# A change to a kernel

A Trainium2 kernel in Tile. Each change is traced through the code before it is run; then its result is given, and at the end why.

## The inputs

From the reference program:

~~~python
D_MODEL = 1024
BATCH = 1
SEQ = 512
DEPTH = 2
GRID_W = 64
CTX_LEN = 256
N_BRANCH = 4
BRANCH_W = 512
RW_HEADS = 8
RW_HEAD = 64
RW_C = RW_HEADS * RW_HEAD
RW_DECAY_LORA = 64
RW_ICLR_LORA = 64
RW_GN_EPS = 64e-5
RW_SHIFT_W = 3 * RW_C + RW_DECAY_LORA + RW_ICLR_LORA
CONV_CH = 512
CONV_K = 31
CONV_LN_EPS = 1e-5
WA_HEADS = 8
WA_KV_HEADS = 2
WA_HEAD = 64
WA_GROUP = WA_HEADS // WA_KV_HEADS
WINDOW = 128
BLOCK = 128
WA_SCALE = WA_HEAD ** -0.5
MLA_HEADS = 8
MLA_Q_RANK = 256
MLA_KV_RANK = 128
MLA_NOPE = 64
MLA_ROPE = 32
MLA_V = 64
MLA_SCALE = (MLA_NOPE + MLA_ROPE) ** -0.5
ROPE_BASE = 10000.0
NORM_EPS = 1e-6
IN_SPLITS = (
    ("rw", RW_SHIFT_W),
    ("cv_glu", 2 * CONV_CH),
    ("wa_q", WA_HEADS * WA_HEAD),
    ("wa_k", WA_KV_HEADS * WA_HEAD),
    ("wa_v", WA_KV_HEADS * WA_HEAD),
    ("mla_dq", MLA_Q_RANK),
    ("mla_dkv", MLA_KV_RANK),
    ("mla_kr", MLA_ROPE),
    ("z", N_BRANCH * BRANCH_W),
    ("gate", N_BRANCH * D_MODEL),
)
~~~

The reference program's inputs, by name, type and shape:

~~~text
x: float32 [1, 512, 1024]
c: float32 [1, 1024]
ctx: float32 [1, 256, 1024]
c_ctx: float32 [1024]
norm_w: float32 [2, 1024]
ada_w: float32 [2, 1024, 3072]
ada_b: float32 [2, 3072]
w_in: float32 [2, 1024, 10016]
rwkv_mu: float32 [2, 1664]
rwkv_w0: float32 [2, 2, 512]
rwkv_w_up: float32 [2, 2, 64, 512]
rwkv_a0: float32 [2, 2, 512]
rwkv_a_up: float32 [2, 2, 64, 512]
rwkv_k_k: float32 [2, 512]
rwkv_k_a: float32 [2, 512]
rwkv_r_k: float32 [2, 8, 64]
rwkv_gn_w: float32 [2, 512]
rwkv_gn_b: float32 [2, 512]
conv_w: float32 [2, 31, 512]
conv_b: float32 [2, 512]
conv_ln_w: float32 [2, 512]
conv_ln_b: float32 [2, 512]
attn_sink: float32 [2, 8]
mla_q_norm: float32 [2, 256]
mla_q_up: float32 [2, 256, 768]
mla_kv_norm: float32 [2, 128]
mla_kv_up: float32 [2, 128, 1024]
w_branch: float32 [2, 4, 512, 1024]
w_out: float32 [2, 1024, 1024]
final_norm_w: float32 [1024]
~~~

## The kernel

This version passes the check below. Parts that the changes do not touch are left out, as marked.

~~~python
import math
from contextlib import ExitStack
import numpy as np
import concourse.bass as bass
import concourse.tile as tile
from concourse import mybir
F32 = mybir.dt.float32
F32R = mybir.dt.float32r
BF16 = mybir.dt.bfloat16
AF = mybir.ActivationFunctionType
ALU = mybir.AluOpType
AX = mybir.AxisListType
PSUM = bass.MemoryType.PSUM
DRAM = bass.MemoryType.DRAM
D = 1024
KT = 8
TC, TX = 256, 512
TT_ = TC + TX
NL = 2
SEG_C, SEG_X = (0, TC), (TC, TT_)
C0 = math.exp(-0.5)
NCH = TT_ // 64
NCC = TC // 64
GT, GC, NG = 256, 4, 3
HALVES = [32 * h + 16 * m + j for m in range(2) for h in range(2) for j in range(16)]
TILES = {}
def _tile_columns():
    cols = []
    def add(name, lst):
        TILES[name] = len(cols)
        cols.append(list(lst) + [-1] * (128 - len(lst)))
# ... lines 32 to 63 left out
def branch_rows(b, i):
    if b == 2:
        return list(range(64 * i, 64 * i + 64)) + list(range(64 * (4 + i), 64 * (4 + i) + 64))
    return list(range(128 * i, 128 * i + 128))
COLS = _tile_columns()
NT = len(COLS)
PAR = {}
def _par_layout():
    off = 0
    for name, n in (("nw", 8), ("adab", 24), ("mu", 13), ("w0", 8), ("a0", 8), ("kk", 4), ("ka", 4),
                    ("rk", 4), ("gnw", 4), ("gnb", 4), ("cb", 4), ("clw", 4), ("clb", 4), ("qn", 2),
                    ("kvn", 1), ("sink", 8), ("cw", 124), ("fnw", 8)):
        PAR[name] = (off, n)
        off += n
    return off
NPAR = _par_layout()
CST = {}
def _constants():
# ... lines 82 to 84 left out
    def add(name, a):
        nonlocal off
        CST[name] = (off, a.shape[1])
        parts.append(a.astype(f))
        off += a.shape[1]
# ... lines 90 to 93 left out
    add("mask", np.tile(np.concatenate([strict, incl], 1), (2, 1)))
    add("blk", np.kron(np.eye(2), np.ones((64, 64))))
    add("ones", np.ones((128, 128)))
    add("scan", np.tile((np.arange(GT) % 64 != 0).astype(f)[None], (128, 1)))
    add("sel", (np.arange(128)[:, None] % 32 == np.arange(2)[None, :]).astype(f))
    return np.concatenate(parts, 1)
CONST = _constants()
NCONST = CONST.shape[1]
def _rope_tables():
# ... lines 103 to 105 left out
    def tab(q4):
        freqs = (np.float32(10000.0) ** (-np.arange(q4, dtype=f) / f(q4))).astype(f)
        cos, sin = np.zeros((4 * q4, TX), f), np.zeros((4 * q4, TX), f)
        for h in range(2):
            ang = pos[h][None, :] * freqs[:, None]
            for m in range(2):
                rows = slice(2 * q4 * h + q4 * m, 2 * q4 * h + q4 * (m + 1))
                cos[rows] = np.cos(ang)
                sin[rows] = np.sin(ang) * (-1 if m == 0 else 1)
        return cos, sin
# ... lines 116 to 121 left out
    return np.concatenate([np.tile(c, (2, 1)), np.tile(s, (2, 1)), m, lo, hi], 1).astype(f)
ROPE = _rope_tables()
def pack(inp):
    f = np.float32
    A = {k: np.asarray(v) for k, v in inp.items()}
# ... lines 127 to 143 left out
    out["w_up"] = np.tile(up.reshape(NL, 4, 64, 512), (1, 1, 2, 1))
# ... lines 145 to 150 left out
    def put(name, a):
        o, n = PAR[name]
        par[:, :, o:o + n] = a.reshape(NL, n, 128).transpose(0, 2, 1)
# ... lines 154 to 168 left out
class Net:
    def __init__(self, es, tc, a, out, taps=None):
        self.es, self.tc, self.nc, self.a, self.out = es, tc, tc.nc, a, out
        self.taps = taps or {}
        self.uid = 0
        nc = self.nc
        self.cp = es.enter_context(tc.tile_pool(name="const", bufs=1))
        self.hp = es.enter_context(tc.tile_pool(name="hx", bufs=KT))
        self.wp = es.enter_context(tc.tile_pool(name="w", bufs=2))
        self.ps = es.enter_context(tc.tile_pool(name="ps", bufs=1, space=PSUM))
        self.dr = es.enter_context(tc.tile_pool(name="dr", bufs=1, space=DRAM))
        self.cst = self.cp.tile([128, NCONST], F32, name="cst")
        nc.sync.dma_start(self.cst, a["cst"])
    def n(self, s):
        self.uid += 1
        return f"{s}_{self.uid}"
    def c(self, name):
        o, n = CST[name]
        return self.cst[:, o:o + n]
    def pm(self, name, i=0, n=1):
        o, _ = PAR[name]
        return self.par[:, o + i:o + i + n]
    def pd(self, n=512):
        return self.ps.tile([128, n], F32, tag="d", name=self.n("d"), bufs=2)
    def pD(self, n):
        return self.psum("D", [128, 512], 4)[:, :n]
    def psum(self, tag, shape, bufs):
        return self.pp.tile(shape, F32, tag=tag, name=self.n(tag), bufs=bufs)
    def pA(self, shape):
        return self.psum("A", shape, 3)
    def pB(self, shape):
        return self.psum("B", shape, 1)
    def pE(self, shape):
        return self.psum("E", shape, 1)
    def pS(self):
        return self.psum("S", [128, 1024], 2)
    def pT(self, shape):
        return self.psum("T", shape, 1)
    def tap(self, name, ap):
        if name in self.taps:
            self.nc.sync.dma_start(self.taps[name], ap)
    def split_w(self, src, n=1024, pool=None, bufs=3, raws=None):
# ... lines 211 to 213 left out
        for o in range(0, n, 512):
            raw = (raws or self.wp).tile([128, 512], F32, tag="raw", name=self.n("raw"), bufs=3)
            hi = pool.tile([128, 512], F32R, tag="wh", name=self.n("wh"), bufs=bufs)
            lo = pool.tile([128, 512], F32R, tag="wl", name=self.n("wl"), bufs=bufs)
# ... lines 218 to 223 left out
    def mm3(self, ps, wh, wl, xh, xl, first, last):
        mm = self.nc.tensor.matmul
        mm(ps, lhsT=wh, rhs=xh, start=first, stop=False)
        mm(ps, lhsT=wh, rhs=xl, start=False, stop=False)
        mm(ps, lhsT=wl, rhs=xh, start=False, stop=last)
    def dense(self, w, xs, segs, psum=None):
        outs = []
        nk = len(xs)
        for s0, s1 in segs:
            ps = (psum or self.pd)(s1 - s0)
            outs.append(ps)
            for h, (wh, wl) in enumerate(w):
                for i in range(4):
                    k, c = 4 * h + i, slice(128 * i, 128 * i + 128)
                    self.mm3(ps, wh[:, c], wl[:, c], xs[k][0][:, s0:s1], xs[k][1][:, s0:s1], k == 0, k == nk - 1)
        return outs
    def proj(self, l, name, segs):
        if (name, segs) in self.begun:
            return self.begun.pop((name, segs))
        return self.dense(self.split_w(self.a["w_in"][l, TILES[name]]), self.hx, segs)
    def begin(self, l, pool):
        names = ("wa", "k0", "v0")
        self.urgent = BP[l]
        ws = [self.split_w(self.a["w_in"][l, TILES[nm]], pool=pool, bufs=6, raws=pool if l else None) for nm in names]
        self.urgent = 0
        for seg in (SEG_C, SEG_X):
            for nm, w in zip(names, ws):
                psum = None if seg == SEG_X and nm != "wa" else self.pD
                self.begun[nm, (seg,)] = self.dense(w, self.hx, (seg,), psum)
    def silu_c(self, xp):
        nc, cp = self.nc, self.cp
        cT = xp.tile([128, 16], F32, name="cT")
        nc.sync.dma_start(cT, self.a["cT"])
        th = xp.tile([128, 16], F32, name="cth")
        nc.scalar.activation(th, cT, AF.Tanh, scale=0.5)
        nc.vector.tensor_scalar(out=th, in0=th, scalar1=0.5, scalar2=0.5, op0=ALU.mult, op1=ALU.add)
        self.sc = cp.tile([128, KT, 32], F32, name="silc")
        nc.vector.memset(self.sc, 0.0)
        nc.vector.tensor_tensor(out=self.sc[:, :, 0:2], in0=cT.rearrange("p (k j) -> p k j", j=2),
                                in1=th.rearrange("p (k j) -> p k j", j=2), op=ALU.mult)
    def ada(self, pool, bufs, psum, l, fts, mod, par):
        nc = self.nc
        m = min(2, len(fts))
        for g in range(0, len(fts), m):
            bank = psum([128, 130 * m])
            ps, pm = bank[:, :128 * m], bank[:, 128 * m:]
            for x, ft in enumerate(fts[g:g + m]):
                for h in range(2):
                    raw = pool.tile([128, 512], F32, tag="araw", name=self.n("ada"), bufs=bufs)
# ... lines 273 to 276 left out
            s = pool.tile([128, 128 * m], F32, tag="adas", name=self.n("adas"), bufs=min(bufs, 2))
# ... lines 278 to 284 left out
    def ada_later(self, pool, mods):
# ... lines 286 to 288 left out
        def load(i):
            raws.append(pool.tile([128, 512], F32, tag="araw", name=self.n("ada"), bufs=ARAW))
            nc.sync.dma_start(raws[-1], self.a["ada_slim"][i])
# ... lines 292 to 294 left out
        for g in range(0, len(fts), 2):
            s = pool.tile([128, 256], F32, tag="adas", name=self.n("adas"), bufs=1)
# ... lines 297 to 315 left out
    def layer_params(self, l):
        nc, cp = self.nc, self.cp
        par = cp.tile([128, NPAR], F32, tag="par", name=f"par{l}", bufs=2)
        nc.sync.dma_start(par, self.a["par"][l])
        mod = cp.tile([128, 24, 2], F32, tag="mod", name=f"mod{l}", bufs=2)
        return par, mod
    def derived(self):
        nc = self.nc
        d = self.cp.tile([128, 64], F32, tag="dpar", name=self.n("dpar"), bufs=1)
# ... lines 325 to 334 left out
    def rstd(self, out, ps, scale, eps):
        nc = self.nc
        nc.vector.tensor_scalar(out=out, in0=ps, scalar1=scale, scalar2=eps, op0=ALU.mult, op1=ALU.add)
        nc.scalar.activation(out, out, AF.Sqrt)
        for i in range(0, out.shape[-1], 128):
            nc.vector.reciprocal(out[:, i:i + 128], out[:, i:i + 128])
    def norm_mod(self, pool, j, xt, sums):
        nc = self.nc
        if j == 0:
            self.modA = self.cp.tile([128, KT, 2], F32, tag="modA", name=self.n("modA"), bufs=1)
            self.hx = [(self.hp.tile([128, TT_], F32R, tag="hxh", name=self.n("hxh")),
                        self.hp.tile([128, TT_], F32R, tag="hxl", name=self.n("hxl"))) for k in range(KT)]
        A = self.modA
        s0, s1 = (SEG_C, SEG_X)[j]
        n = s1 - s0
        rs = pool.tile([128, n], F32, tag=f"rs{j}", name=self.n("rs"), bufs=1)
        self.rstd(rs, sums, 1.0 / D, 1e-6)
        for k in range(KT):
# ... lines 353 to 358 left out
            t = pool.tile([128, n], F32, tag=f"hxt{j}", name=self.n("hxt"), bufs=3)
# ... lines 360 to 362 left out
            nc.vector.scalar_tensor_tensor(out=lo[:, s0:s1], in0=t, scalar=sh,
                                           in1=hi[:, s0:s1].bitcast(F32), op0=ALU.add, op1=ALU.subtract)
    def shift_mix(self, rp, ps, m, o):
        nc = self.nc
        n = o.shape[-1]
        f = rp.tile([128, TX + 2], F32, tag="f", name=self.n("f"), bufs=FB)
        nc.gpsimd.memset(f[:, 0:n + 2:n + 1], 0.0)
        nc.scalar.copy(f[:, 1:1 + n], ps)
        nc.vector.tensor_tensor(out=o, in0=f[:, 0:n], in1=f[:, 2:2 + n], op=ALU.add)
        nc.scalar.activation(f[:, 1:1 + n], f[:, 1:1 + n], AF.Identity, scale=self.dp["mu1"][:, m:m + 1])
        nc.vector.scalar_tensor_tensor(out=o, in0=o, scalar=self.dp["muh"][:, m:m + 1],
                                       in1=f[:, 1:1 + n], op0=ALU.mult, op1=ALU.add)
    def rwkv(self, l, rp):
# ... lines 376 to 378 left out
        both = (SEG_C, SEG_X)
        early = (("f", TX + 2, FB), ("stg", TX, STG), ("cu", TX + 30, 1), ("cacc", TX, 1))
        for tag, n, bufs in (("KB", 1024, 4), ("KR", 1024, 4), ("v2", 512, 4), ("KBt", 512, 2), ("VU", 512, 2),
                             ("X0", 256, 2), ("Xc", 128, 2), ("M", 128, 3), ("MD", 128, 2), ("o0", 256, 1),
                             ("o1", 512, 1), ("gsq", 256, 1), ("gb", 256, 1)) + (early if l else ()) + (("G", 1024, 7),):
            rp.tile([128, n], F32, tag=tag, name=self.n(tag), bufs=bufs)
        self.TM = rp.tile([128, 2 * NCH, 64], F32, tag="TM", name=self.n("TM"), bufs=1)
        right = ExitStack()
        self.rq = rq = right.enter_context(self.tc.tile_pool(name=f"q{l}", bufs=1, side="right", reuse_waits="tile"))
        for tag, n, bufs in (("wup", 512, 1), ("wul", 256, 1), ("r", GT, RB), ("tmp", GT, 4), ("kk", GT, 1),
                             ("th", GT, 1), ("kd", GT, 2), ("big", 1024, 3)):
            rq.tile([128, n], F32, tag=tag, name=self.n(tag), bufs=bufs)
        wa = self.dr.tile([2, 128, TT_], F32, name=self.n("wa"))
        self.rkv = {}
        def lora(segs):
            for ps, (s0, s1) in zip(self.proj(l, "wa", segs), segs):
                both = rp.tile([128, 2, TX], F32, tag="KB", name=self.n("wab"), bufs=4)
                x, hi = both[:, 0, :s1 - s0], both[:, 1, :s1 - s0]
                self.shift_mix(rp, ps, 12, x)
                nc.scalar.activation(x[0:64], x[0:64], AF.Tanh)
                nc.scalar.copy(hi.bitcast(F32R), x)
                nc.vector.tensor_tensor(out=x.bitcast(F32R), in0=x, in1=hi, op=ALU.subtract)
                nc.scalar.dma_start(wa[0, 0:64, s0:s1], hi[0:64])
                nc.scalar.dma_start(wa[0, 64:128, s0:s1], x[0:64])
                nc.scalar.dma_start(wa[1, 0:64, s0:s1], x[64:128])
                nc.scalar.dma_start(wa[1, 64:128, s0:s1], hi[64:128])
        units = self.side_units(l, rp)
        def fill(n):
            for _ in range(min(n, len(units))):
                units.pop(0)()
        for segs in ((SEG_C,), (SEG_X,)):
            lora(segs)
            self.rwkv_proj(l, rp, 0, "kv", segs)
        if not self.last:
            self.rwkv_proj(l, rp, 0, "r", both)
# ... lines 414 to 423 left out
        for p in range(4):
# ... lines 425 to 443 left out
            self.rwkv_post(rp, p, st)
            if p == 3:
                self.window_rope()
            if p < 2:
# ... lines 448 to 451 left out
    def rwkv_proj(self, l, rp, p, names="kvr", segs=(SEG_C, SEG_X)):
        nc = self.nc
        for nm in names:
            sg = (SEG_X,) if self.last and nm == "r" else segs
            if (nm, p) not in self.rkv:
                self.rkv[nm, p] = self.dr.tile([128, TT_], F32, tag=f"{nm}mix", name=self.n(f"{nm}mix"), bufs=4)
            for ps, (s0, s1) in zip(self.proj(l, f"{nm}{p}", sg), sg):
                t = self.stage(rp, s1 - s0)
                self.shift_mix(rp, ps, 4 * "rkv".index(nm) + p, t)
                nc.sync.dma_start(self.rkv[nm, p][:, s0:s1], t)
    def stage(self, rp, n):
        return rp.tile([128, TX], F32, tag="stg", name=self.n("stg"), bufs=STG)[:, :n]
    def rwkv_state(self, l, rp, p):
        nc = self.nc
        st = {"p": p, "KB": {}, "KR": {}, "v2": {}, "M": None, "o": {}, "c": None}
        st["wup"] = self.rq.tile([128, 2, 2, 128], F32R, tag="wup", name=self.n("wup"), bufs=1)
        st["wul"] = self.rq.tile([128, 2, 128], F32R, tag="wul", name=self.n("wul"), bufs=1)
        for x in range(2):
            raw = self.rq.tile([128, 256], F32, tag="tmp", name=self.n("wraw"), bufs=4)
            hi, rows = st["wup"][:, x].rearrange("p d c -> p (d c)"), slice(64 * x, 64 * x + 64)
            nc.sync.dma_start(raw, self.a["w_up"][l, p][:, 256 * x:256 * x + 256])
            nc.scalar.copy(hi, raw)
            nc.vector.tensor_tensor(out=st["wul"][rows].rearrange("p d c -> p (d c)"), in0=raw[rows],
                                    in1=hi[rows].bitcast(F32), op=ALU.subtract)
        st["Dl"] = rp.tile([128, 2, NCH], F32, tag="Dl", name=self.n("Dl"), bufs=2)
        st["bon"] = self.dr.tile([128, TT_], F32, tag="bon", name=self.n("bon"), bufs=2)
        return st
    def rwkv_prep(self, rp, g, wa, st):
# ... lines 480 to 484 left out
        for x in ((0,) if g == 0 else (1, 2) if g == 1 else ()):
            st["KB"][x] = rp.tile([128, 2, GC, 2, 64], F32, tag="KB", name=self.n("KB"), bufs=4)
            st["KR"][x] = rp.tile([128, GC, 2, 2, 64], F32, tag="KR", name=self.n("KR"), bufs=4)
            st["v2"][x] = rp.tile([128, GC, 2, 64], F32, tag="v2", name=self.n("v2"), bufs=4)
        dest = (g, (0, 2, 1)[g])
        ch = lambda ap: ap.rearrange("p (c t) -> p c t", t=64)
        T = lambda nm, tag="tmp", bufs=4: self.rq.tile([128, GT], F32, tag=tag, name=self.n(nm), bufs=bufs)
        V, S, P = nc.vector, nc.scalar, nc.gpsimd
# ... lines 493 to 495 left out
        big = self.rq.tile([128, 4, GT], F32, tag="big", name=self.n("kvx"), bufs=3)
# ... lines 497 to 502 left out
        def lora(ps, x, d):
            rows = slice(64 * x, 64 * x + 64)
            nc.tensor.matmul(ps, lhsT=st["wup"][:, x, d], rhs=xl[:, x].bitcast(F32R), start=True, stop=False)
            nc.tensor.matmul(ps, lhsT=st["wul"][rows, d], rhs=xl[rows, x].bitcast(F32R), start=False, stop=True)
        nc.gpsimd.tensor_copy(st["v2"][dest[0]][:, :, 1, :], ch(v))
        S.copy(st["v2"][dest[1]][:, :, 0, :], ch(v)[:, ::-1, ::-1])
        sq = T("sq")
        S.activation(sq, k, AF.Square, scale=col("kk", p))
        ps = self.pE([128, n])
        nc.tensor.matmul(ps, lhsT=self.c("blk"), rhs=sq, start=True, stop=True)
        kk = T("kk", "kk", 1)
        V.tensor_scalar(out=kk, in0=ps, scalar1=1e-24, scalar2=None, op0=ALU.max)
        V.reciprocal(kk, kk)
        V.scalar_tensor_tensor(out=kk, in0=k, scalar=col("kk", p), in1=kk, op0=ALU.mult, op1=ALU.mult)
        kds = []
        for d in range(2):
# ... lines 519 to 535 left out
            L = T("L")
            V.tensor_tensor_scan(out=L, data0=self.c("scan"), data1=lw, initial=0.0, op0=ALU.mult, op1=ALU.add)
            E = self.rq.tile([128, GC, 65], F32, tag="E", name=self.n("E"), bufs=1)
# ... lines 539 to 559 left out
    def rwkv_gram(self, rp, st):
# ... lines 561 to 563 left out
        for c in range(0, NCH, 2):
            x, cl = c // GC, c % GC
            KB, KR = st["KB"][x], st["KR"][x]
            w = 64 if (self.last and x == 0) else 128
            G = rp.tile([128, 2, 2, 2, 128], F32, tag="G", name=self.n("G"), bufs=NCH // 2 + 1)
# ... lines 569 to 582 left out
    def rwkv_inverse(self, rp, st):
        nc = self.nc
        V, S, P = nc.vector, nc.scalar, nc.gpsimd
        Gs = st["G"]
        nb = 2 * NCH
        T = lambda nm: self.rq.tile([128, 32, 32], F32, tag="big", name=self.n(nm), bufs=3)
        AT, B, X = T("AT"), T("B"), T("X")
# ... lines 590 to 597 left out
        V.transpose(out=flat(B), in_=flat(AT))
        P.memset(X, 0.0)
        P.memset(flat(X)[:, ::33], 1.0)
        tmp = self.rq.tile([128, 256], F32, tag="Xt", name=self.n("Xt"), bufs=1)
# ... lines 602 to 607 left out
        U, TA = T("U"), T("TA")
        V.transpose(out=TA.rearrange("p q s -> p s q"), in_=X)
        V.transpose(out=U.rearrange("p q t -> p t q"), in_=X.rearrange("p s t -> p t s"))
        return U, TA
    def rwkv_factors(self, st, U, TA):
        nc = self.nc
        S, P = nc.scalar, nc.gpsimd
        TM, nb = self.TM, 2 * NCH
        Y = self.rq.tile([128, 32, 32], F32, tag="big", name=self.n("Y"), bufs=3)
# ... lines 617 to 644 left out
    def rwkv_chunk(self, rp, st, c):
        cur = st["c"] or self.chunk_front(rp, st, c)
        st["c"] = self.chunk_front(rp, st, c + 2) if c + 2 < NCH else None
        self.chunk_back(rp, st, c, *cur)
    def chunk_front(self, rp, st, c):
        nc = self.nc
        V, S, mm = nc.vector, nc.scalar, nc.tensor.matmul
        half = (slice(0, 64), slice(64, 128))
        ident = self.c("ident")
        g, cl = c // GC, c % GC
        KB, v2, G = st["KB"][g], st["v2"][g], st["G"][c // 2]
        T = lambda nm, shape, bufs=2: rp.tile(shape, F32, tag=nm, name=self.n(nm), bufs=bufs)
# ... lines 657 to 665 left out
        VU = T("VU", [128, 2, 2, 2, 64])
# ... lines 667 to 678 left out
    def chunk_back(self, rp, st, c, KBt, VU, X0):
        nc, tc = self.nc, self.tc
        V, S, P, mm = nc.vector, nc.scalar, nc.gpsimd, nc.tensor.matmul
# ... lines 682 to 684 left out
        T = lambda nm, shape, bufs=2: rp.tile(shape, F32, tag=nm, name=self.n(nm), bufs=bufs)
        read = not (self.last and g == 0)
        Ms = []
        for i in range(2):
            M = st["M"]
            Ms.append(M)
            D = Dl[:, :, c + i:c + i + 1]
# ... lines 692 to 694 left out
            X = X0[:, i]
            if M is not None:
# ... lines 697 to 699 left out
                X = T("Xc", [128, 2, 64])
# ... lines 701 to 716 left out
            MD = T("MD", [128, 2, 64])
# ... lines 718 to 736 left out
        if c == e0:
            st["o"][sg] = rp.tile([128, 64 * (e1 - e0)], F32, tag=f"o{sg}", name=self.n("o"), bufs=1)
# ... lines 739 to 747 left out
    def rwkv_post(self, rp, p, st):
        nc = self.nc
        V, S = nc.vector, nc.scalar
        for g in range(1 if self.last else 0, NG):
            n = GT
            s0, s1 = GT * g, GT * g + GT
            b = 0 if g == 0 else s0 - TC
            x = st["o"][min(g, 1)][:, b:b + n]
            bv = rp.tile([128, n], F32, tag="gb", name=self.n("bl"), bufs=1)
            nc.sync.dma_start(bv, st["bon"][:, s0:s1])
            ps = self.pE([128, n])
            nc.tensor.matmul(ps, lhsT=self.c("blk"), rhs=x, start=True, stop=True)
            V.scalar_tensor_tensor(out=x, in0=ps, scalar=-1.0 / 64, in1=x, op0=ALU.mult, op1=ALU.add)
            sq = rp.tile([128, n], F32, tag="gsq", name=self.n("gsq"), bufs=1)
            S.activation(sq, x, AF.Square)
            ps = self.pE([128, n])
            nc.tensor.matmul(ps, lhsT=self.c("blk"), rhs=sq, start=True, stop=True)
            V.tensor_scalar(out=sq, in0=ps, scalar1=1.0 / 64, scalar2=64e-5, op0=ALU.mult, op1=ALU.add)
            S.activation(sq, sq, AF.Sqrt)
            V.reciprocal(sq, sq)
            V.tensor_tensor(out=x, in0=x, in1=sq, op=ALU.mult)
            S.activation(x, x, AF.Identity, bias=self.pm("gnb", p), scale=self.pm("gnw", p))
            V.tensor_tensor(out=x, in0=x, in1=bv, op=ALU.add)
            nc.sync.dma_start(self.y[0][:, p, s0:s1], x)
    def side_units(self, l, rp):
        nc = self.nc
        V, S = nc.vector, nc.scalar
        both = (SEG_C, SEG_X)
        full = both if l < NL - 1 else (SEG_X,)
        self.sp, self.cv = {}, self.dr.tile([128, 4, TT_], F32, name=self.n("cv"))
        def store(name, t, s0, s1):
            if name not in self.sp:
                self.sp[name] = self.dr.tile([128, TT_], F32, tag="sp" + name, name=self.n("sp" + name), bufs=1)
            nc.sync.dma_start(self.sp[name][:, s0:s1], t)
        def plain(name, segs):
            for ps, (s0, s1) in zip(self.proj(l, name, segs), segs):
                t = self.stage(rp, s1 - s0)
                S.copy(t, ps)
                store(name, t, s0, s1)
        def glu(i):
            ts = []
            for ps, (s0, s1) in zip(self.proj(l, f"gb{i}", full), full):
                ts.append(self.stage(rp, s1 - s0))
                S.activation(ts[-1], ps, AF.Tanh, scale=0.5)
            for t, ps, (s0, s1) in zip(ts, self.proj(l, f"ga{i}", full), full):
                V.scalar_tensor_tensor(out=t, in0=t, scalar=1.0, in1=ps, op0=ALU.add, op1=ALU.mult)
                store(f"u{i}", t, s0, s1)
            self.conv_taps(l, rp, i)
        def gate(b, i):
            for ps, (s0, s1) in zip(self.proj(l, f"z{b}{i}", full), full):
                t = self.stage(rp, s1 - s0)
                S.activation(t, ps, AF.Tanh, scale=0.5)
                V.scalar_tensor_tensor(out=t, in0=t, scalar=1.0, in1=ps, op0=ALU.add, op1=ALU.mult)
                store(f"z{b}{i}", t, s0, s1)
        def mix(b, f):
            for ps, (s0, s1) in zip(self.proj(l, f"g{b}{f}", full), full):
                t = self.stage(rp, s1 - s0)
                S.activation(t, ps, AF.Tanh, scale=0.5)
                store(f"g{b}{f}", t, s0, s1)
        units = [lambda i=i: glu(i) for i in range(4)]
        units += [lambda a=a: plain(*a) for a in (("ak", both), ("av", both), ("q0", full), ("q1", full), ("q2", full),
                                                  ("q3", full), ("dkv", both), ("kr", both), ("dq0", full), ("dq1", full))]
        units += [lambda b=b, i=i: gate(b, i) for b in range(4) for i in range(4)]
        units += [lambda f=f: mix(*f) for f in AHEAD[l]]
        return units
    def conv_taps(self, l, rp, i):
        nc, tc = self.nc, self.tc
        V, S = nc.vector, nc.scalar
        with tc.high_priority(-1000000):
            for s0, s1 in (SEG_C, SEG_X) if l < NL - 1 else (SEG_X,):
                n = s1 - s0
                u = rp.tile([128, TX + 30], F32, tag="cu", name=self.n("cu"), bufs=1)
# ... lines 820 to 822 left out
                acc = rp.tile([128, TX], F32, tag="cacc", name=self.n("cacc"), bufs=1)[:, :n]
# ... lines 824 to 831 left out
    def conv_norm(self, l, cp):
        nc = self.nc
        V, S, P_ = nc.vector, nc.scalar, nc.gpsimd
        wide = lambda ap: ap.unsqueeze(1).to_broadcast([128, 4, CN])
        for s0 in range(TC if l == NL - 1 else 0, TT_, CN)[::-1]:
            x = cp.tile([128, 4, CN], F32, tag="cx", name=self.n("cx"), bufs=1)
            t = cp.tile([128, 4, CN], F32, tag="ctmp", name=self.n("ctmp"), bufs=1)
            r = t[:, 2]
            def total(a):
                nc.vector.tensor_tensor(out=t[:, 0:2], in0=a[:, 0:2], in1=a[:, 2:4], op=ALU.add)
                nc.vector.tensor_tensor(out=r, in0=t[:, 0], in1=t[:, 1], op=ALU.add)
            nc.sync.dma_start(x, self.cv[:, :, s0:s0 + CN])
            total(x)
            yield
            ps = self.pT([128, CN])
            nc.tensor.matmul(ps, lhsT=self.c("ones"), rhs=r, start=True, stop=True)
            V.scalar_tensor_tensor(out=x, in0=wide(ps), scalar=-1.0 / 512, in1=x, op0=ALU.mult, op1=ALU.add)
            S.activation(t, x, AF.Square)
            total(t)
            yield
            ps = self.pT([128, CN])
            nc.tensor.matmul(ps, lhsT=self.c("ones"), rhs=r, start=True, stop=True)
            self.rstd(r, ps, 1.0 / 512, 4e-5)
            V.tensor_tensor(out=x, in0=x, in1=wide(r), op=ALU.mult)
            for i in range(4):
                S.activation(x[:, i], x[:, i], AF.Identity, bias=self.dp["clbh"][:, i:i + 1], scale=self.dp["clwh"][:, i:i + 1])
            S.activation(t, x, AF.Tanh)
            V.scalar_tensor_tensor(out=x, in0=t, scalar=1.0, in1=x, op0=ALU.add, op1=ALU.mult)
            nc.sync.dma_start(self.y[1][:, :, s0:s0 + CN], x)
            yield
    def softmax(self, ap, rows, scale, sink=None):
        nc = self.nc
        V, S = nc.vector, nc.scalar
        n = len(rows)
        st = ap.tile([128, 6, 4], F32, tag="st", name=self.n("st"), bufs=3)
# ... lines 867 to 883 left out
    def pt_copy(self, out, in_):
        self.alt = getattr(self, "alt", 0) + 1
        if self.alt % 2:
            self.nc.scalar.copy(out, in_)
        else:
            self.nc.vector.tensor_copy(out, in_)
    def window_inputs(self, l):
        nc = self.nc
        self.wr = ExitStack()
        self.wq = ap = self.wr.enter_context(self.tc.tile_pool(name=f"wq{l}", bufs=1, side="right", reuse_waits="tile"))
        self.rt = ap.tile([128, 2 * TX + 256], F32, tag="rope", name=self.n("rope"), bufs=1)
        nc.sync.dma_start(self.rt[:, :2 * TX], self.a["rope"][:, :2 * TX])
        nc.sync.dma_start(self.rt[:, 2 * TX:], self.a["rope"][:, 3 * TX:])
        self.ak = ap.tile([128, TT_], F32, tag="ak", name=self.n("ak"), bufs=1)
        nc.sync.dma_start(self.ak, self.sp["ak"])
        self.aq = self.window_queries(TC, TT_)
        self.av = ap.tile([128, TT_], F32, tag="av", name=self.n("av"), bufs=1)
        nc.sync.dma_start(self.av, self.sp["av"])
        wide = ap.tile([128, 2 * TT_], F32, tag="akh", name=self.n("qr"), bufs=1)
        self.partners = [self.rotated("ak")] + [self.rotated(f"q{i}", wide[:, TX * i:TX * i + TX]) for i in range(3)]
    def rotated(self, name, t=None):
        if t is None:
            t = self.wq.tile([128, TX], F32, tag="rtmp", name=self.n("rtmp"), bufs=1)
        for r in range(0, 128, 32):
            self.nc.sync.dma_start(t[r:r + 32], self.sp[name][r ^ 32:(r ^ 32) + 32, TC:])
        return t
    def window_queries(self, s0, s1):
        q = self.wq.tile([128, 4, TX], F32, tag="aq", name=self.n("aq"), bufs=1)[:, :, :s1 - s0]
        for i in range(4):
            self.nc.sync.dma_start(q[:, i], self.sp[f"q{i}"][:, s0:s1])
        return q
    def window_rope(self):
        nc = self.nc
        rt = self.rt
        cos, sin = rt[:, 0:TX], rt[:, TX:2 * TX]
        self.mk = mk = self.wq.tile([128, 3, 128], BF16, tag="wmask", name=self.n("wmask"), bufs=1)
        nc.vector.tensor_copy(mk[:, 0:2], rt[:, 2 * TX:].rearrange("p (a b) -> p a b", a=2))
        nc.vector.tensor_copy(mk[:, 2], self.c("ident"))
        for i, x in enumerate([self.ak[:, TC:]] + [self.aq[:, j] for j in range(4)]):
            t = self.partners[i] if i < 4 else self.rotated("q3")
            nc.vector.tensor_tensor(out=t, in0=t, in1=sin, op=ALU.mult)
            nc.vector.tensor_tensor(out=x, in0=x, in1=cos, op=ALU.mult)
            nc.gpsimd.tensor_tensor(out=x, in0=x, in1=t, op=ALU.add)
            if i == 3:
                self.window_keys()
    def window_keys(self):
        nc, k = self.nc, self.ak
        self.kh = self.wq.tile([128, 2, TT_], F32R, tag="akh", name=self.n("akh"), bufs=1)
        for kv in range(2):
            rows = slice(64 * kv, 64 * kv + 64)
            for half in (rows, slice(64 - 64 * kv, 128 - 64 * kv)):
                nc.scalar.copy(self.kh[half, kv], k[rows])
    def window(self, l, ap, nxt):
        nc = self.nc
        V, S, P_ = nc.vector, nc.scalar, nc.gpsimd
        both = (SEG_C, SEG_X)
        full = both if l < NL - 1 else (SEG_X,)
        ident = self.c("ident")
        k, v, mk = self.ak, self.av, self.mk
        sk8 = self.cp.tile([128, 8], F32, tag="sk8", name=self.n("sk8"), bufs=1)
        V.tensor_scalar(out=sk8, in0=self.pm("sink", 0, 8), scalar1=8.0, scalar2=None, op0=ALU.mult)
        vt = ap.tile([128, 6, 128], F32, tag="avt", name=self.n("avt"), bufs=1)
        for g in (0, 3):
            ps = self.pT([128, 3, 128])
            for b in range(3):
                nc.tensor.transpose(ps[:, b], v[:, 128 * (g + b):128 * (g + b) + 128], ident)
            S.copy(vt[:, g:g + 3], ps)
        kl = self.wq.tile([128, TT_], F32R, tag="av", name=self.n("akl"), bufs=1)
        for kv in range(2):
            rows = slice(64 * kv, 64 * kv + 64)
            V.tensor_tensor(out=kl[rows], in0=k[rows], in1=self.kh[rows, kv].bitcast(F32), op=ALU.subtract)
# ... lines 955 to 958 left out
        def stack(q, kv):
            t = ap.tile([128, 512], F32R, tag="aqs", name=self.n("aqs"), bufs=2)
            rows, other = slice(64 * kv, 64 * kv + 64), slice(64 - 64 * kv, 128 - 64 * kv)
            tv = t.rearrange("p (i t) -> p i t", i=4)
            S.copy(tv[rows], q[rows])
            V.tensor_tensor(out=tv[other], in0=q[rows], in1=tv[rows].bitcast(F32), op=ALU.subtract)
            return t
        def scores(q, kv, b, lo, hi, nb, lat):
            ps = self.pS()
            rows = slice(64 * kv, 64 * kv + 64)
            parts = [(TC, 0, TC)] + ([(512, TC + 128 * lo, 128 * (hi - lo))] if lat else [])
            with self.tc.manual_schedule(engines={mybir.EngineType.PE}):
                for o, c, n in parts:
                    nc.tensor.matmul(ps[:, o:o + n], lhsT=q, rhs=self.kh[:, kv, c:c + n], start=True, stop=False)
                    nc.tensor.matmul(ps[:, o:o + n], lhsT=q[rows], rhs=kl[rows, c:c + n], start=False,
                                     stop=o < 512)
                if lat:
                    edges = ([(b - 1 - lo, 0)] if b > 0 else []) + ([(b + 1 - lo, 1)] if b < nb - 1 else [])
                    for o, w in edges:
                        nc.tensor.matmul(ps[:, 512 + 128 * o:512 + 128 * o + 128], lhsT=mk[:, 2], rhs=mk[:, w],
                                         start=False, stop=(o, w) == edges[-1])
            return ps[:, 512 - TC:512 + 128 * (hi - lo)]
        def readout(Ps, kblocks, kv, acc, dst):
            rows = slice(64 * kv, 64 * kv + 64)
            for x, kb in enumerate(kblocks):
                pt = self.pT([128, 4, 128])
                for i in range(4):
                    nc.tensor.transpose(pt[:, i], Ps[i][:, 128 * x:128 * x + 128], ident)
                PT = ap.tile([128, 512], F32, tag="aPT", name=self.n("aPT"), bufs=2)
                self.pt_copy(PT, pt.rearrange("p a b -> p (a b)"))
                nc.tensor.matmul(acc[rows].rearrange("p a b -> p (a b)"), lhsT=vt[:, kb, rows], rhs=PT,
                                 start=x == 0, stop=x == len(kblocks) - 1)
                for _ in range(ASTEP):
                    next(ada, None)
            if kv:
                st = ap.tile([128, 4, 128], F32, tag="aO", name=self.n("aO"), bufs=1)
                S.copy(st, acc)
                nc.sync.dma_start(dst, st)
        for seg in full[::-1]:
# ... lines 998 to 1001 left out
            for b in range(nb):
# ... lines 1003 to 1005 left out
                for kv in range(2):
                    Ps = [ap.tile([128, 640], F32, tag="aP", name=self.n("aP"), bufs=8)[:, :128 * len(kblocks)]
                          for i in range(4)]
                    qt = stack(qs[:, :, 128 * b:128 * b + 128], kv)
                    self.softmax(ap, [(lambda i=i: scores(qt[:, 128 * i:128 * i + 128], kv, b, lo, hi, nb, lat),
                                       Ps[i]) for i in range(4)], WA_SCALE,
                                 (self.pm("sink", 4 * kv, 4), sk8[:, 4 * kv:4 * kv + 4]))
                    units += 1
                    if units >= CONV_AT:
                        next(conv, None)
                    if pending:
                        readout(*pending.pop())
                    acc = self.pE([128, 4, 128]) if kv == 0 else acc
                    pending.append((Ps, kblocks, kv, acc, self.y[2][:, :, s0 + 128 * b:s0 + 128 * b + 128]))
        readout(*pending.pop())
        for rest in (conv, ada):
            for _ in rest:
                pass
    def hilo(self, pool, src, tag, rows=128, bufs=1):
        n = src.shape[-1]
        hi = pool.tile([128, n], F32R, tag=tag + "h", name=self.n(tag + "h"), bufs=bufs)
        lo = pool.tile([128, n], F32R, tag=tag + "l", name=self.n(tag + "l"), bufs=bufs)
        self.nc.scalar.copy(hi[:rows], src)
        self.nc.vector.tensor_tensor(out=lo[:rows], in0=src, in1=hi[:rows].bitcast(F32), op=ALU.subtract)
        return hi, lo
    def mla(self, l, ap):
        nc = self.nc
        V, S, P_ = nc.vector, nc.scalar, nc.gpsimd
        both = (SEG_C, SEG_X)
        full = both if l < NL - 1 else (SEG_X,)
        ident = self.c("ident")
        rp = ap.tile([128, TX], F32, tag="rope", name=self.n("ropem"), bufs=1)
        nc.sync.dma_start(rp, self.a["rope"][:, 2 * TX:3 * TX])
        def load(name, s0, s1, tag):
            t = ap.tile([128, s1 - s0], F32, tag=tag, name=self.n(name), bufs=1)
            nc.sync.dma_start(t, self.sp[name][:, s0:s1])
            return t
        def weights(src, tag):
            w = ap.tile([128, src.shape[-1]], F32, tag="mPT", name=self.n("mw"), bufs=2)
            nc.sync.dma_start(w, src)
            return self.hilo(ap, w, tag)
        def normed(xs, par):
            n = xs[0].shape[-1]
            r = ap.tile([128, n], F32, tag="mO", name=self.n("mrs"), bufs=1)
            ps = self.pS()[:, :n]
            for i, x in enumerate(xs):
                sq = ap.tile([128, n], F32, tag="mtmp", name=self.n("msq"), bufs=1) if i else r
# ... lines 1053 to 1062 left out
        ck = ap.tile([128, TT_], F32, tag="ck", name=self.n("ck"), bufs=1)
        ckh = ap.tile([128, TT_], F32R, tag="mKh", name=self.n("ckh"), bufs=1)
        ckl = ap.tile([128, TT_], F32R, tag="mKl", name=self.n("ckl"), bufs=1)
# ... lines 1066 to 1071 left out
        vt = ap.tile([128, 6, 512], F32, tag="mvt", name=self.n("mvt"), bufs=1)
# ... lines 1073 to 1078 left out
        Kh = ap.tile([128, TT_], F32R, tag="mKh", name=self.n("mKh"), bufs=1)
        Kl = ap.tile([128, TT_], F32R, tag="mKl", name=self.n("mKl"), bufs=1)
        rr = slice(64, 96)
        kr = load("kr", TC, TT_, "mqh")
        t = ap.tile([128, TX], F32, tag="mtmp", name=self.n("mt"), bufs=1)
        V.tensor_tensor(out=t[rr], in0=kr[96:128], in1=rp[96:128], op=ALU.mult)
        V.tensor_tensor(out=kr[rr], in0=kr[rr], in1=rp[rr], op=ALU.mult)
        V.tensor_tensor(out=kr[rr], in0=kr[rr], in1=t[rr], op=ALU.add)
        S.copy(Kh[rr, TC:], kr[rr])
        V.tensor_tensor(out=Kl[rr, TC:], in0=kr[rr], in1=Kh[rr, TC:].bitcast(F32), op=ALU.subtract)
        kc = load("kr", 0, TC, "mqh")
        S.copy(Kh[rr, :TC], kc[rr])
        V.tensor_tensor(out=Kl[rr, :TC], in0=kc[rr], in1=Kh[rr, :TC].bitcast(F32), op=ALU.subtract)
        pending = []
        def readout(Ps, h, nb, nk, s0, s1):
# ... lines 1094 to 1096 left out
            for kb in range(nk):
# ... lines 1098 to 1100 left out
                PT = ap.tile([128, n], F32, tag="mPT", name=self.n("mPT"), bufs=2)
# ... lines 1102 to 1104 left out
            st = ap.tile([128, n], F32, tag="mO", name=self.n("mO"), bufs=1)
            S.copy(st[rows], acc[rows])
            nc.sync.dma_start(self.y[3][rows, h // 2, s0:s1], st[rows])
        for s0, s1 in full[::-1]:
# ... lines 1109 to 1115 left out
            for hp in range(4):
                qw = weights(self.a["q_up"][l][:, 512 * hp:512 * hp + 512], "mw")
                ku = ap.tile([128, 128], F32, tag="mku", name=self.n("mku"), bufs=2)
                nc.sync.dma_start(ku, self.a["kv_up"][l][:, 128 * hp:128 * hp + 128])
                for hh in range(2):
# ... lines 1121 to 1133 left out
                    qf = ap.tile([128, n], F32, tag="mtmp", name=self.n("mqf"), bufs=1)
# ... lines 1135 to 1142 left out
                    def scores(b):
                        bs = slice(128 * b, 128 * b + 128)
                        ps = self.pS()
                        for k0 in range(0, t1, 512):
                            k1 = min(k0 + 512, t1)
                            self.mm3(ps[:, k0:k1], qh[0:96, bs], ql[0:96, bs], Kh[0:96, k0:k1], Kl[0:96, k0:k1], True, True)
                        return ps[:, :t1]
                    Ps = []
                    for b in range(nb):
                        P = ap.tile([128, TT_], F32, tag="mP", name=self.n("mP"), bufs=MP)[:, :t1]
# ... lines 1153 to 1158 left out
    def merge(self, l, mp, gp, order, nmp, nxt):
        nc = self.nc
        V, S, P_ = nc.vector, nc.scalar, nc.gpsimd
# ... lines 1162 to 1165 left out
        ep = es.enter_context(self.tc.tile_pool(name=f"e{l}", bufs=1, reuse_waits="tile"))
        for n, b in enumerate(order):
            up, nb = ((gp, 1), (ep, 2))[n // 3]
            us = []
            for i in range(4):
                y = up.tile([128, TT_], F32, tag="yl", name=self.n("yl"), bufs=nb)
                nc.sync.dma_start(y[:, t0:t1], self.y[b][:, i, t0:t1])
                zt = up.tile([128, TT_], F32, tag="zt", name=self.n("zt"), bufs=nb)
                nc.sync.dma_start(zt[:, t0:t1], self.sp[f"z{b}{i}"][:, t0:t1])
                V.tensor_tensor(out=zt[:, t0:t1], in0=zt[:, t0:t1], in1=y[:, t0:t1], op=ALU.mult)
                uh = up.tile([128, TT_], F32R, tag="uh", name=self.n("uh"), bufs=4)
                ul = up.tile([128, TT_], F32R, tag="ul", name=self.n("ul"), bufs=4)
# ... lines 1178 to 1180 left out
            for f in range(8):
                th = gp.tile([128, TT_], F32, tag="gt", name=self.n("gt"), bufs=2)
# ... lines 1183 to 1189 left out
                if first:
                    m[f] = mp.tile([128, TT_], F32, tag="m", name=self.n("m"), bufs=8)
# ... lines 1192 to 1200 left out
        op = es.enter_context(self.tc.tile_pool(name=f"o{l}", bufs=1, reuse_waits="tile"))
        if not last:
            self.pp = nmp.enter_context(self.tc.tile_pool(name=f"ps0{l + 1}", bufs=1, space=PSUM, reuse_waits="tile"))
            self.np = nmp.enter_context(self.tc.tile_pool(name=f"nm{l + 1}", bufs=1, side="right", reuse_waits="tile"))
            for tag in ("wh", "wl"):
                self.np.tile([128, 512], F32R, tag=tag, name=self.n(tag), bufs=6)
        ms = []
        for f in range(8):
            pool, th, tl, nb = (self.hp, "hxh", "hxl", None) if last else (gp, "uh", "ul", 4) if f < 4 else (op, "mh", "ml", 4)
            hi = pool.tile([128, TT_], F32R, tag=th, name=self.n("mh"), bufs=nb)
            lo = pool.tile([128, TT_], F32R, tag=tl, name=self.n("ml"), bufs=nb)
# ... lines 1212 to 1214 left out
        g = self.cp.tile([128, 8, 2], F32, tag="g4", name=self.n("g4"), bufs=1)
        V.tensor_scalar(out=g, in0=self.mod[:, 16:24, :], scalar1=0.25, scalar2=None, op0=ALU.mult)
# ... lines 1217 to 1220 left out
        acc = gp.tile([128, TT_], F32, tag="zt", name=self.n("sqs"), bufs=1)
        sums = {h: self.pr.tile([128, h[1] - h[0]], F32, tag=f"R{i}", name=self.n("R"), bufs=1)
                for i, h in enumerate(parts)}
        for f, sg in steps:
            u0, u1 = sg[0][0], sg[-1][1]
            x = op.tile([128, TT_], F32, tag="xr", name=self.n("xr"), bufs=2)
            nc.sync.dma_start(x[:, u0:u1], self.x_res[f][:, u0:u1])
            if xn[f] is None:
                xn[f] = mp.tile([128, TT_], F32, tag="m", name=self.n("xn"), bufs=8)
# ... lines 1230 to 1239 left out
            sq = acc if f == 0 else gp.tile([128, TT_], F32, tag="gt", name=self.n("sq"), bufs=2)
# ... lines 1241 to 1254 left out
    def final_norm(self, pool, xn, ps, s0, s1):
        nc = self.nc
        n = s1 - s0
        y = pool.tile([128, KT, n], F32, tag="fy", name=self.n("fy"), bufs=2)
        for k in range(KT):
            nc.scalar.activation(y[:, k], xn[k][:, s0:s1], AF.Identity, scale=self.pm("fnw", k))
        rs = pool.tile([128, n], F32, tag="frs", name=self.n("frs"), bufs=2)
# ... lines 1262 to 1268 left out
    def run(self):
        nc, tc, a = self.nc, self.tc, self.a
        self.low_engine = nc.gpsimd
        self.y = [self.dr.tile([128, 4, TT_], F32, name=f"y{b}") for b in range(4)]
        xt, held = [], ExitStack()
        xp = held.enter_context(tc.tile_pool(name="x0", bufs=1))
        self.silu_c(xp)
        for k in range(KT):
            t = xp.tile([128, TT_], F32, name=f"x{k}")
# ... lines 1278 to 1284 left out
        pp = held.enter_context(tc.tile_pool(name="ps0", bufs=1, space=PSUM, reuse_waits="tile"))
# ... lines 1286 to 1289 left out
        acc = xp.tile([128, TT_], F32, name="sqs")
        nc.scalar.activation(acc, xt[0], AF.Square)
        for k in range(1, KT):
            sq = xp.tile([128, TT_], F32, tag="sq", name=self.n("sq"), bufs=2)
# ... lines 1294 to 1296 left out
        for ps, (s0, s1) in zip(sums, (SEG_C, SEG_X)):
# ... lines 1298 to 1300 left out
        pool = nmp.enter_context(tc.tile_pool(name="nm0", bufs=1, reuse_waits="tile"))
        for j in range(2):
            self.norm_mod(pool, j, xt, sums[j])
        for l in range(NL):
# ... lines 1305 to 1308 left out
            with tc.tile_pool(name=f"p1{l}", bufs=4, reuse_waits="tile") as rp, \
                    tc.tile_pool(name=f"ps1{l}", bufs=1, space=PSUM, reuse_waits="tile") as self.pp:
# ... lines 1311 to 1314 left out
            mp = held.enter_context(tc.tile_pool(name=f"m{l}", bufs=1, reuse_waits="tile"))
            with tc.tile_pool(name=f"g{l}", bufs=1, reuse_waits="tile") as gp:
                self.gp = gp
                with tc.tile_pool(name=f"ps2{l}", bufs=1, space=PSUM, reuse_waits="tile") as self.pp:
                    with tc.tile_pool(name=f"w{l}", bufs=1, reuse_waits="tile") as ap:
                        self.window(l, ap, nxt)
                    self.wr.close()
                    with tc.tile_pool(name=f"l{l}", bufs=1, reuse_waits="tile") as ap:
# ... lines 1323 to 1325 left out
                self.pr = held.enter_context(tc.tile_pool(name=f"psr{l}", bufs=1, space=PSUM, reuse_waits="tile"))
                xt = self.merge(l, mp, gp, (0, 1, 2, 3), nmp, nxt)
                pool = self.np
            if l < NL - 1:
                x1 = self.dr.tile([KT, 128, TT_], F32, name="x1")
# ... lines 1331 to 1334 left out
CONV_AT = 3
CN = 256
MP = 7
BP = (1, 0)
WARM = 8
ARAW = 2
ASTEP = 1
PRIO = (0, 1000000)
FB, STG = 2, 2
RB = 1
FILL = (3, 3, 5, 7, 10)
AHEAD = tuple([(2, 7 - i) for i in range(n)] for n in (2, 8))
WA_SCALE = 64 ** -0.5
MLA_SCALE = 96 ** -0.5
def kernel(**inputs):
# ... lines 1350 to 1353 left out
    aps = {k: nc.dram_tensor(f"in_{k}", v.shape, mybir.dt.from_np(v.dtype), kind="ExternalInput").ap()
           for k, v in arrays.items()}
    out = nc.dram_tensor("out_y", (KT, 128, TX), F32, kind="ExternalOutput").ap()
# ... lines 1357 to 1362 left out
~~~

## The check

Each version is built for the chip and then run in the instruction-level simulator with its race detector on. The run must end, and the outputs must be finite and agree with the reference within bounds. A version can fail by a data race, a semaphore race, a deadlock, NaN or inf, wrong values, a read of memory that it has not written, or a refusal by the build. The simulator fills memory that was never written with NaN and refuses most reads of bytes that still belong to an earlier tile. Tile gives a tile its slot at its first write; tiles of one tag take their slots in the order in which the code first writes them, while other ready work may be reordered; a deadlock over slots is found when the kernel is built. The race detector takes semaphore waits and drains, with what follows from them, as order. Queue order serves between TensorE's matmuls and transposes, except in the row-tile case below; on another engine it does not order a compute instruction's write after an earlier compute instruction's read, whatever the distance. It also counts as data races, when nothing orders them, two engines on one PSUM bank and 32-partition quadrant, reads included; two matmuls from different row tiles of one tiling mode into one bank and quadrant; and two Pool instructions in which different Q7 cores both read or both write the same 16 partitions, the cores being counted from each operand's start partition. A wait on an engine's compute instruction covers its earlier compute instructions. Most reads of SBUF or PSUM bytes last written under another tensor's name are refused, padding included.

## Change 1, to the kernel above

~~~diff
--- before.py
+++ after.py
@@ -441,9 +441,12 @@
             if p == 2:
                 right.close()
                 self.window_inputs(l)
+            if p == 3:
+                self.window_values()
             self.rwkv_post(rp, p, st)
             if p == 3:
                 self.window_rope()
+                self.window_low()
             if p < 2:
                 self.rwkv_proj(l, rp, p + 2)
             fill(FILL[p + 1])
@@ -891,9 +894,10 @@
         nc = self.nc
         self.wr = ExitStack()
         self.wq = ap = self.wr.enter_context(self.tc.tile_pool(name=f"wq{l}", bufs=1, side="right", reuse_waits="tile"))
-        self.rt = ap.tile([128, 2 * TX + 256], F32, tag="rope", name=self.n("rope"), bufs=1)
-        nc.sync.dma_start(self.rt[:, :2 * TX], self.a["rope"][:, :2 * TX])
-        nc.sync.dma_start(self.rt[:, 2 * TX:], self.a["rope"][:, 3 * TX:])
+        self.rt = ap.tile([128, 2 * TX], F32, tag="rope", name=self.n("rope"), bufs=1)
+        nc.sync.dma_start(self.rt, self.a["rope"][:, :2 * TX])
+        self.bm = ap.tile([128, 256], F32, tag="avt", name=self.n("bm"), bufs=1)
+        nc.sync.dma_start(self.bm, self.a["rope"][:, 3 * TX:])
         self.ak = ap.tile([128, TT_], F32, tag="ak", name=self.n("ak"), bufs=1)
         nc.sync.dma_start(self.ak, self.sp["ak"])
         self.aq = self.window_queries(TC, TT_)
@@ -916,9 +920,6 @@
         nc = self.nc
         rt = self.rt
         cos, sin = rt[:, 0:TX], rt[:, TX:2 * TX]
-        self.mk = mk = self.wq.tile([128, 3, 128], BF16, tag="wmask", name=self.n("wmask"), bufs=1)
-        nc.vector.tensor_copy(mk[:, 0:2], rt[:, 2 * TX:].rearrange("p (a b) -> p a b", a=2))
-        nc.vector.tensor_copy(mk[:, 2], self.c("ident"))
         for i, x in enumerate([self.ak[:, TC:]] + [self.aq[:, j] for j in range(4)]):
             t = self.partners[i] if i < 4 else self.rotated("q3")
             nc.vector.tensor_tensor(out=t, in0=t, in1=sin, op=ALU.mult)
@@ -933,25 +934,33 @@
             rows = slice(64 * kv, 64 * kv + 64)
             for half in (rows, slice(64 - 64 * kv, 128 - 64 * kv)):
                 nc.scalar.copy(self.kh[half, kv], k[rows])
+    def window_values(self):
+        nc = self.nc
+        self.mk = mk = self.wq.tile([128, 3, 128], BF16, tag="wmask", name=self.n("wmask"), bufs=1)
+        nc.vector.tensor_copy(mk[:, 0:2], self.bm.rearrange("p (a b) -> p a b", a=2))
+        nc.vector.tensor_copy(mk[:, 2], self.c("ident"))
+        self.vt = self.wq.tile([128, 6, 128], F32, tag="avt", name=self.n("avt"), bufs=1)
+        for g in (0, 3):
+            ps = self.pA([128, 3, 128])
+            for b in range(3):
+                nc.tensor.transpose(ps[:, b], self.av[:, 128 * (g + b):128 * (g + b) + 128], self.c("ident"))
+            nc.scalar.copy(self.vt[:, g:g + 3], ps)
+    def window_low(self):
+        self.kl = self.wq.tile([128, TT_], F32R, tag="av", name=self.n("akl"), bufs=1)
+        for kv in range(2):
+            rows = slice(64 * kv, 64 * kv + 64)
+            self.nc.vector.tensor_tensor(out=self.kl[rows], in0=self.ak[rows], in1=self.kh[rows, kv].bitcast(F32),
+                                         op=ALU.subtract)
     def window(self, l, ap, nxt):
         nc = self.nc
         V, S, P_ = nc.vector, nc.scalar, nc.gpsimd
         both = (SEG_C, SEG_X)
         full = both if l < NL - 1 else (SEG_X,)
         ident = self.c("ident")
-        k, v, mk = self.ak, self.av, self.mk
+        mk = self.mk
         sk8 = self.cp.tile([128, 8], F32, tag="sk8", name=self.n("sk8"), bufs=1)
         V.tensor_scalar(out=sk8, in0=self.pm("sink", 0, 8), scalar1=8.0, scalar2=None, op0=ALU.mult)
-        vt = ap.tile([128, 6, 128], F32, tag="avt", name=self.n("avt"), bufs=1)
-        for g in (0, 3):
-            ps = self.pT([128, 3, 128])
-            for b in range(3):
-                nc.tensor.transpose(ps[:, b], v[:, 128 * (g + b):128 * (g + b) + 128], ident)
-            S.copy(vt[:, g:g + 3], ps)
-        kl = self.wq.tile([128, TT_], F32R, tag="av", name=self.n("akl"), bufs=1)
-        for kv in range(2):
-            rows = slice(64 * kv, 64 * kv + 64)
-            V.tensor_tensor(out=kl[rows], in0=k[rows], in1=self.kh[rows, kv].bitcast(F32), op=ALU.subtract)
+        vt, kl = self.vt, self.kl
         pending = []
         units = 0
         conv = self.conv_norm(l, ap)
~~~

### Trace

1. The diff, hunk by hunk.
   - `rwkv`: at p == 3, `window_values()` runs before `rwkv_post` and `window_low()` after `window_rope()`.
   - `window_inputs`: `self.rt` shrinks to 1024 columns. A new `self.bm` [128,256] takes tag "avt" of pool wq and gets its own sync DMA.
   - `window_rope`: the three lines building `mk` go.
   - New `window_values`: `mk` (tag "wmask"), then `vt` [128,6,128] under tag "avt" of wq, with PSUM from `pA` in place of `pT`.
   - New `window_low`: `kl` under tag "av".
   - `window`: those builds go, along with locals `k` and `v`. `vt` leaves pool `ap`.

2. Does `bm` hold its bytes before the first read? `nc.sync.dma_start(self.bm, self.a["rope"][:, 3 * TX:])` writes all 256 columns at p == 2. `_rope_tables` concatenates c, s (512 columns each), `m`, `lo`, `hi`. The old code copied the same slice `3 * TX:` into 256 columns, so the source width is 256. The reader is `tensor_copy(mk[:, 0:2], self.bm.rearrange(...))` at p == 3, giving [128,2,128] on both sides. Tile derives the DMA wait from the tile access. The write under the name bm is the last one before that read.

3. Does any reader still want columns 1024 and up of `rt`? `window_rope` uses `rt[:, 0:TX]` and `rt[:, TX:2 * TX]`, that is 0..511 and 512..1023. The mask reader moved to `bm`. MLA loads its own table from `2 * TX:3 * TX`. No printed reader goes past the end.

4. Tag "avt", bufs=1: could slot sharing deadlock or clobber? First writes in code order are bm (p == 2) and vt (p == 3, the first `nc.scalar.copy(self.vt[:, g:g + 3], ps)`). The only reader of bm is the `mk` copy, written before the vt copies. That copy waits only on the DMA and the wmask slot, never on vt, so bm is released and vt's first write waits for it on ScalarE. There is no cycle. The slot must hold 768 words while the first tile has 256; the slots of a tag are sized to the largest tile, giving 3072 B.

5. Tag "av": av (DMA at p == 2), then kl. Readers of av are now the six transposes: g=0 gives columns 0:128, 128:256, 256:384; g=3 gives 384:512, 512:640, 640:768. All are traced in `window_values`, before `window_low`, so av's release precedes kl's first write. Without an early read of av the slot would stay held; here the reads come first. The transposes need av's load and a `pA` slot, nothing from kl.

6. `kl` contents: `in0=self.ak[rows]`, `in1=self.kh[rows, kv]`. Is `ak` final and `kh` written? In `window_rope`, i=0 rotates `ak[:, TC:]`, and at i==3 `self.window_keys()` fills kh for both kv and both halves. `window_low` follows the whole loop. For kv=0, rows 0:64; for kv=1, rows 64:128. kh[64:128, 1] is written by the `half = rows` copy. Both SBUF inputs start on the same partition, 0 or 64, so the VectorE quadrant hazard does not arise. kl is written on all 128 partitions, and `scores` reads `kl[rows, c:c + n]`, the matching rows. Nothing writes `ak` between this point and the window.

7. PSUM. `pA([128, 3, 128])` is 384 fp32 = 1536 B, one 2 KiB bank. Is tag "A" in the pool open at that moment? `self.pp` is then `ps1{l}`. In the window phase S takes two 2-bank slots, T and E one each, and "d" two, so eight banks are already full there. A therefore belongs to an earlier pool, presumably ps1 through the left-out chunk code. If so, three slots already exist and the bank count does not grow. Three fp32 transposes share a bank. The Trainium skill's PSUM page says clearing written-bits leaves data in place, and that packed transposes are fine because nothing accumulates. ScalarE's copy reads the bank after all three, by Tile's dependency. The next g takes another slot. No collision between engines follows.

8. Lifetimes across pools. `vt`, `kl` and `mk` live in wq, closed by `self.wr.close()` after `window` returns, and `readout`'s matmuls are traced inside it. The `pA` tiles end with their ScalarE copies; ps2 opens with `reuse_waits="tile"`, so its tiles wait for those accesses. The wq slots over the old rq tiles carry the same kind of wait, which covers the new bm and vt too.

9. Space at p == 2 and 3. wq words: rope 1024, avt 768, ak 768, aq 2048, av 768, akh 1536, rtmp 512, wmask 192: 7616 words = 30464 B, up 2048. For rp: KB and KR 8192, v2 2048, KBt and VU 2048, X0 512, Xc 256, M 384, MD 256, o0 and o1 768, gsq and gb 512, f 1028, stg 1024, cu 542, cacc 512, G 7168, TM 1536, Dl 48: 26834 words = 107336 B. hx 49152 B. w (raw, wh, wl three each) 18432 B. Constants: tables about 770 words if ident and mask are 128 each, par 472, mod 96, silc 256, the rest about 104: 1698 words = 6792 B. The sum is 212176 B; rounding to 32 B adds about 112, giving 212288. The Trainium skill's SBUF page gives about 208 KiB usable, 212992 B. The margin is near 700 B. Parts of `chunk_back`, `rwkv` and `_constants` are left out, so a hidden tile could spend it; the printed ones do not. A separate mask slot would have added 1024 B and gone over, so sharing "avt" is what keeps this inside.

10. During the window phase wq gains 2048 B and `ap` loses its 3072 B "avt", a net fall of 1024 B.

11. Removed names: `k` and `v` inside `window`. The printed uses are gone: `scores` uses `self.kh` and `kl`, `readout` uses `vt`, and `edges` uses `mk`. `window` is partly left out (955 to 958, 998 to 1005), so a use there cannot be excluded from the page.

12. New neighbours on queues. In code order, PE gets six transposes before `rwkv_post`'s `pE` matmuls; ScalarE gets two copies before the Square; VectorE gets the mk copies. These touch no tile of `rwkv_post`, and Tile supplies the waits on av and the PSUM slots. `sp["av"]` was already loaded at p == 2, so no load moves before its store.

13. Weighing. No fault follows from a printed line. The riskiest access is vt's first write into the slot of bm, closed by the `mk` copy preceding it in `window_values`; the tightest count is SBUF, which fits by a few hundred bytes. The forecast is a pass, with a space refusal as the main remaining risk.

Verdict before the run: it passes the check (chance of passing: 84 in 100).

### Result

The version passed the check.

## Why change 1 passed

A near version was refused by the build:

~~~text
ValueError: Not enough space for pool "wq0" with 30.75 kb per partition, max_allocated=0 in MemoryType.SB. There was 30.28125 kb per partition left
  Pool allocated at kernel.py:896
  line 1365, in kernel: with tile.TileContext(nc) as tc, ExitStack() as es:
~~~

From that version to this one:

~~~diff
--- before.py
+++ after.py
@@ -895,7 +895,8 @@
         self.wr = ExitStack()
         self.wq = ap = self.wr.enter_context(self.tc.tile_pool(name=f"wq{l}", bufs=1, side="right", reuse_waits="tile"))
-        self.rt = ap.tile([128, 2 * TX + 256], F32, tag="rope", name=self.n("rope"), bufs=1)
-        nc.sync.dma_start(self.rt[:, :2 * TX], self.a["rope"][:, :2 * TX])
-        nc.sync.dma_start(self.rt[:, 2 * TX:], self.a["rope"][:, 3 * TX:])
+        self.rt = ap.tile([128, 2 * TX], F32, tag="rope", name=self.n("rope"), bufs=1)
+        nc.sync.dma_start(self.rt, self.a["rope"][:, :2 * TX])
+        self.bm = ap.tile([128, 256], F32, tag="avt", name=self.n("bm"), bufs=1)
+        nc.sync.dma_start(self.bm, self.a["rope"][:, 3 * TX:])
         self.ak = ap.tile([128, TT_], F32, tag="ak", name=self.n("ak"), bufs=1)
         nc.sync.dma_start(self.ak, self.sp["ak"])
@@ -920,7 +921,4 @@
         rt = self.rt
         cos, sin = rt[:, 0:TX], rt[:, TX:2 * TX]
-        self.mk = mk = self.wq.tile([128, 3, 128], BF16, tag="wmask", name=self.n("wmask"), bufs=1)
-        nc.vector.tensor_copy(mk[:, 0:2], rt[:, 2 * TX:].rearrange("p (a b) -> p a b", a=2))
-        nc.vector.tensor_copy(mk[:, 2], self.c("ident"))
         for i, x in enumerate([self.ak[:, TC:]] + [self.aq[:, j] for j in range(4)]):
             t = self.partners[i] if i < 4 else self.rotated("q3")
@@ -939,4 +937,7 @@
     def window_values(self):
         nc = self.nc
+        self.mk = mk = self.wq.tile([128, 3, 128], BF16, tag="wmask", name=self.n("wmask"), bufs=1)
+        nc.vector.tensor_copy(mk[:, 0:2], self.bm.rearrange("p (a b) -> p a b", a=2))
+        nc.vector.tensor_copy(mk[:, 2], self.c("ident"))
         self.vt = self.wq.tile([128, 6, 128], F32, tag="avt", name=self.n("avt"), bufs=1)
         for g in (0, 3):
~~~

The tightest place is SBUF while pool `wq0` is open beside `rp`. The rule, from the message, is that the pool's slots together must fit what is left per partition. Tiles of one tag with `bufs=1` share one slot, sized to the largest of them.

The near version kept `rt` at `2 * TX + 256` columns and also held "avt" for `vt`. Its words are rope 1280, avt 768, ak 768, aq 2048, av 768, akh 1536, rtmp 512, wmask 192: 7872, or 31488 B. That is the message's 30.75 kb. Left were 30.28125 kb, 31008 B, so it missed by 480 B.

Here `self.bm = ap.tile([128, 256], F32, tag="avt", ...)` puts the mask columns in the slot that `vt` takes later. `rt` falls to 1024 words, the pool to 7616 words, 30464 B: 544 B below that limit, assuming the rest is unchanged.

Sharing is sound because the only reader of `bm`, `tensor_copy(mk[:, 0:2], self.bm...)`, does not wait on `vt`; here it also moved into `window_values` ahead of `vt`'s first write. `bm` can then be released without anything that waits on `vt`. The same order serves "av": six transposes read `av` before `window_low` writes `kl`.

On a chip. No chip run of this version is shown, and a pass in the simulator leaves that open.

The trace in hindsight. Step 9 decided it: the pool sum of 7616 words, and the remark that a separate mask slot "would have added 1024 B and gone over", which the near version's refusal confirms; step 4 closed the shared slot.

One number is off in step 9: "The margin is near 700 B". The message's 31008 B left less 30464 B gives 544 B. The margin was counted from 212992 B, the page's about 208 KiB taken as exact.

Step 7 rested on left-out lines for tag "A" in `ps1`, and steps 9 and 11 named theirs. The pass settles that the A tiles fit and that no removed local was still used in `window`. The trace named no fault.

To carry over. When a change keeps a tile longer in a pool close to the SBUF limit, add up the pool's slots in bytes. If a new tile shares a slot to fit, check that its last read does not wait on the next tile or on anything that waits on that tile.
